# A change to a kernel

A Trainium2 kernel in raw Bass. Each change is traced through the code before it is run; then its result is given, and at the end why.

## The inputs

From the reference program:

~~~python
D_MODEL = 1024
BATCH = 1
SEQ = 1024
DEPTH = 1
MIX_WIDTH = D_MODEL // 2
HG_KEY_DIM = 128
HG_HEADS = MIX_WIDTH // HG_KEY_DIM
HG_VAL_DIM = MIX_WIDTH // HG_HEADS
HG_KEY_WIDTH = HG_HEADS * HG_KEY_DIM
HG_WIDTH = HG_HEADS * HG_VAL_DIM
HG_CHUNK = 64
DIFF_HEAD_DIM = 64
DIFF_HEADS = MIX_WIDTH // (2 * DIFF_HEAD_DIM)
DIFF_QK_WIDTH = DIFF_HEADS * 2 * DIFF_HEAD_DIM
DIFF_V_WIDTH = DIFF_HEADS * 2 * DIFF_HEAD_DIM
Q_BLOCK = 128
IN_WIDTH = 2 * HG_KEY_WIDTH + 2 * HG_WIDTH + 2 * DIFF_QK_WIDTH + 2 * DIFF_V_WIDTH + 2 * D_MODEL
RMS_EPS = 1e-6
kernel_name = "hybrid_hgrn2_diffattn_gated_block"
_drawn_inputs = setup_inputs
def setup_inputs(seed: int = 0) -> dict:
    key = jax.random.key(seed)
    ks = jax.random.split(key, 20)
    f32 = jnp.float32
    n = lambda k, shape, s: jax.random.normal(k, shape, f32) * s
    return {
        "x": n(ks[0], (BATCH, SEQ, D_MODEL), 1.0),
        "c": n(ks[1], (BATCH, D_MODEL), 1.0),
        "w_ada": n(ks[2], (DEPTH, D_MODEL, 3 * D_MODEL), D_MODEL ** -0.5),
        "b_ada": n(ks[3], (DEPTH, 3 * D_MODEL), 0.01),
        "g_pre": 1.0 + n(ks[4], (DEPTH, D_MODEL), 0.02),
        "g_post": 1.0 + n(ks[5], (DEPTH, D_MODEL), 0.02),
        "w_in": n(ks[6], (DEPTH, D_MODEL, IN_WIDTH), D_MODEL ** -0.5),
        "lb_logits": n(ks[7], (DEPTH + 1, HG_KEY_WIDTH), 0.5),
        "hg_norm_gain": 1.0 + n(ks[8], (DEPTH, HG_WIDTH), 0.02),
        "lambda_q1": n(ks[9], (DEPTH, DIFF_HEAD_DIM), 0.1),
        "lambda_k1": n(ks[10], (DEPTH, DIFF_HEAD_DIM), 0.1),
        "lambda_q2": n(ks[11], (DEPTH, DIFF_HEAD_DIM), 0.1),
        "lambda_k2": n(ks[12], (DEPTH, DIFF_HEAD_DIM), 0.1),
        "diff_norm_gain": 1.0 + n(ks[13], (DEPTH, DIFF_V_WIDTH), 0.02),
        "w_branch_a": n(ks[14], (DEPTH, HG_WIDTH, D_MODEL), HG_WIDTH ** -0.5),
        "w_branch_b": n(ks[15], (DEPTH, DIFF_V_WIDTH, D_MODEL), DIFF_V_WIDTH ** -0.5),
        "w_out": n(ks[16], (DEPTH, D_MODEL, D_MODEL), D_MODEL ** -0.5),
    }
def setup_inputs(seed=0):
    import zlib
    import numpy as np
    out = dict(_drawn_inputs(seed))
    spreads = {}
    factors = {'b_ada': 3.826,
     'g_pre': 3.243,
     'g_post': 13.595,
     'hg_norm_gain': 31.342,
     'lambda_q1': 27.691,
     'lambda_k1': 41.558,
     'lambda_k2': 37.352,
     'diff_norm_gain': 38.007,
     'lambda_q2': 8.0}
    for name, (base, spread) in spreads.items():
        noise = np.random.default_rng([zlib.crc32(name.encode()), seed]).standard_normal(out[name].shape)
        drawn = base * np.exp(spread * noise) if base else spread * noise
        out[name] = __import__('jax').numpy.asarray(drawn.astype(out[name].dtype))
    for name, factor in factors.items():
        out[name] = (out[name] * factor).astype(out[name].dtype)
    return out
~~~

## The kernel

This version passes the check below. Parts that the changes do not touch are left out, as marked.

~~~python
from contextlib import ExitStack
import numpy as np
import concourse.bass as bass
from concourse import mybir
ALU = mybir.AluOpType
ACT = mybir.ActivationFunctionType
AX_X = mybir.AxisListType.X
F32 = mybir.dt.float32
F32R = mybir.dt.float32r
I32 = mybir.dt.int32
P = 128
D = 1024
S = 1024
KT = D // P
NT = S // P
HALF = 512
HEADS = 4
# ... lines 18 to 32 left out
GROUPS = 4 * (HEADS + 2)
# ... lines 34 to 41 left out
def tile_of(g, j):
    r, pair = divmod(g, 4)
    if r < HEADS:
        return PAIRS[pair][j], r
    return ("ma" if r == HEADS else "mb"), 2 * pair + j
# ... lines 47 to 65 left out
ROUND_SLOTS = 2 * ROUND
ROWS = [7, 6, 5, 4, 3, 2, 1, 0]
QK_AT = [2, 7, 12, 17, 22, 27, 32, 36]
EXP_AT = [4, 9, 14, 19, 24, 29, 34, 37]
COMB_AT = [6, 11, 16, 21, 26, 31, 35, 39]
# ... lines 71 to 83 stand in the diff
SUM_LOW_AT = {17: M6, 21: M5, 26: M7, 30: M4}
EVICT_AT = {19: (2, 0), 23: (2, 1), 27: (3, 0), 29: (3, 1)}
SECOND = [2, 3, 4, 7, 0, 1, 5, 6]
PIECES = [(0, 2), (2, 4), (4, 8)]
def units(m):
    out = []
    for h in range(HEADS):
        s = m - ROUND_SLOTS * (h + 1)
        for name, at in (("dvt", DVT_AT), ("ssb", SSB_AT)):
            out += [(name, h, z) for z in range(2) if s == at[z]]
        for p, i in enumerate(ROWS):
            if s == PV_AT[p]:
                out.append(("pv", h, i))
            if s == QK_AT[p]:
                out.append(("qk", h, i))
            out += [("tr", h, 2 * i + half) for half, at in enumerate(TR_AT[p]) if s == at]
    for h in range(HEADS):
        s = m - ROUND_SLOTS * h
        if s in LEV_AT:
            out.append(("lev", h, LEV_AT.index(s)))
        for name, at in (("vt", VT_AT), ("kt", KT_AT), ("st", ST_AT), ("o", O_AT), ("ssa", SSA_AT)):
            out += [(name, h, z) for z in range(2) if s == at[z]]
    return out
def attention(m, at):
    return [(h, z) for h in range(HEADS) for z in range(len(at)) if m == ROUND_SLOTS * (h + 1) + at[z]]
def recurrence(m, at, first=None):
    return [(h, z) for h in range(HEADS) for z in range(len(at))
            if m == ROUND_SLOTS * h + (first if first and h == 0 else at)[z]]
ORDER = [u for m in range(SLOTS) for u in units(m)]
AT = {u: n for n, u in enumerate(ORDER)}
BANK_Y = {"ssa": "act", "pv": "act", "kt": "act", "o": "act", "lev": "dve", "st": "dve"}
BANK_X = {"tr": "act", "vt": "act", "dvt": "act", "ssb": "act"}
# ... lines 116 to 120 left out
    return before(u, [k for k, e in BANK_Y.items() if e == "act"])
def y_dve(u):
    return before(u, [k for k, e in BANK_Y.items() if e == "dve"])
# ... lines 124 to 131 left out
def build(nc, x, c, w_ada, b_ada, g_pre, g_post, w_in, lb_logits, hg_norm_gain, lambda_q1, lambda_k1,
          lambda_q2, lambda_k2, diff_norm_gain, w_branch_a, w_branch_b, w_out, out):
    ctx = ExitStack()
    with ctx:
        BLOCK = 4096
        START = SCRATCH + 128
        def block_at(name, at, n=1, dt=F32, shape=None):
            return nc.alloc_sbuf_tensor_at(name, shape or [P, int(n * 1024)], dt, offset=START + int(at * BLOCK))
# ... lines 140 to 155 left out
        snap_b = block_at("snap_b", 35.5, 0.5)
        q = block_at("q", 36)
        k = block_at("k", 37)
        f = block_at("f", 38)
# ... lines 160 to 165 stand in the diff
        gate_a = block_at("gate_a", 42)
        stage = block_at("stage", 43)
        dq = block_at("dq", 44)
        dk = block_at("dk", 45)
        va_tok = block_at("va_tok", 46)
        p0 = [block_at(f"p0_{n}", 47 + n) for n in range(2)]
        p1 = block_at("p1", 49)
        at = block_at("at", 50)
        gate_b = block_at("gate_b", 51)
# ... lines 175 to 180 stand in the diff
        acc_g = block_at("acc_g", 53)
        Y_AT = [36, 38, 40, 41, 43, 37, 39, 42]
        y = [block_at(f"y{m}", Y_AT[m]) for m in range(KT)]
        y_all = block_at("y_all", 44, 8)
        sb = [y_all[:, m * S:(m + 1) * S] for m in range(KT)]
        o_raw = [[block_at(f"o_raw{b}{h}", (0, 12)[b] + h) for h in range(HEADS)] for b in range(2)]
# ... lines 187 to 203 left out
        def small(name, n, dt=F32):
            t = nc.alloc_sbuf_tensor_at(name, [P, n], dt, offset=small_at[0])
            small_at[0] += 4 * ((n + 7) // 8 * 8)
            return t
# ... lines 208 to 213 stand in the diff
        def col(n):
            used[0] += n
            return cols[:, used[0] - n:used[0]]
        c_col, b_mod, b_gate = col(KT), col(2 * KT), col(KT)
        pre_col, post_col = col(KT), col(KT)
        gain_a, gain_b, lb_raw = col(HEADS), col(HEADS), col(2 * HEADS)
# ... lines 220 to 225 left out
        lb_diff, lb, one_less_lb = col(HEADS), col(HEADS), col(HEADS)
# ... lines 227 to 232 left out
        o_dram = [nc.dram_tensor(f"o_kept{b}", [HEADS, P, S], F32).ap() for b in "ab"]
        pj = [ctx.enter_context(nc.psum_tensor(f"pj{n}", [P, HALF], F32)) for n in range(2)]
        sp = ctx.enter_context(nc.psum_tensor("sp", [P, 2, 1024], F32))
        bx = ctx.enter_context(nc.psum_tensor("bx", [P, HALF], F32))
        by = ctx.enter_context(nc.psum_tensor("by", [P, HALF], F32))
        def sem(name):
            return ctx.enter_context(nc.semaphore(name))
# ... lines 240 to 245 left out
        s_const = sem("s_const")
        s_sigc = sem("s_sigc")
# ... lines 248 to 279 left out
        s_unit = {n: sem("s_u_" + n) for n in ("ssa", "pv", "tr", "ssb", "vt", "lev", "kt", "dvt", "st", "o", "br", "qk")}
# ... lines 281 to 283 left out
        s_max = sem("s_max")
        s_nm = sem("s_nm")
        s_exp = sem("s_exp")
        s_comb = sem("s_comb")
        s_upd = sem("s_upd")
# ... lines 289 to 294 stand in the diff
        s_obh = sem("s_obh")
        s_kept = [sem(f"s_kept{b}") for b in "ab"]
        s_or = [sem(f"s_or{b}") for b in "ab"]
        s_ohi = [sem(f"s_ohi{b}") for b in "ab"]
        s_olo = [sem(f"s_olo{b}") for b in "ab"]
# ... lines 300 to 322 left out
        nc_ok = nc.allow_non_contiguous_dma(reason="columns of small vectors")
        ctx.enter_context(nc_ok)
        block = ctx.enter_context(nc.Block())
        mod_bank = sp[:, 1, HALF:2 * HALF]
        br_banks = [by, bx, sp[:, 1, 0:HALF], sp[:, 1, HALF:2 * HALF]]
        first_banks = [[by[:, :], bx[:, :]], [pj[0][:, :], pj[1][:, :]],
                       [sp[:, 0, 0:HALF], sp[:, 0, HALF:2 * HALF]], [sp[:, 1, 0:HALF], mod_bank]]
        XT_BANKS = [0, 1, 2, 3, 4, 5, 6, 0, 4, 5, 6, 4, 5, 6, 4, 5]
        xt_bank = [[first_banks[j][th] for th in range(2) for j in range(4)][n] for n in XT_BANKS]
        def part(t, n):
            return t[:, n * HALF:(n + 1) * HALF]
# ... lines 334 to 339 left out
            v = y_all[:, :].rearrange("p (k n) -> p k n", k=KT)
            return v[:, 4 * kh:4 * kh + 4, (t + 4 * j) * P:(t + 4 * j + 1) * P]
        def in_four(t):
            return t.rearrange("p (k n) -> p k n", k=4)
        def y_free(eng, e):
# ... lines 345 to 351 stand in the diff
        @block.sync
        def _(sp_):
            def load_w(g):
                for m in range(4):
                    j, kh = divmod(m, 2)
# ... lines 357 to 360 left out
            def load_wb(m):
# ... lines 362 to 367 left out
                sp_.dma_start(wb_raw[m % 2][:, :].rearrange("p (k n) -> p k n", k=HEADS),
# ... lines 369 to 390 left out
            for g in range(2, GROUPS):
# ... lines 392 to 403 left out
                if pair == 3 and 1 <= r <= HEADS:
                    sp_.wait_ge(s_oah, 2 * r)
                    sp_.dma_start(o_dram[0][r - 1], oa[:, :]).then_inc(s_kept[0], 16)
                if pair == 1 and 2 <= r <= HEADS + 1:
                    sp_.wait_ge(s_obh, 2 * (r - 1))
                    sp_.dma_start(o_dram[1][r - 2], ob[:, :]).then_inc(s_kept[1], 16)
            for b in range(2):
                sp_.wait_ge(s_kept[b], 16 * HEADS)
# ... lines 412 to 415 left out
            for h in range(HEADS):
                sp_.dma_start(o_raw[0][h][:, :], o_dram[0][h]).then_inc(s_or[0], 16)
            sp_.wait_ge(s_proj, use(STEPS - PROD + M5) + 1)
            for h in range(HEADS):
                sp_.dma_start(o_raw[1][h][:, :], o_dram[1][h]).then_inc(s_or[1], 16)
            def load_wo(n, dst, kh, nh):
                src = w_out[0, kh * HALF:(kh + 1) * HALF, nh * HALF:(nh + 1) * HALF].rearrange("(k p) n -> p k n", p=P)
# ... lines 423 to 426 left out
            sp_.wait_ge(s_olo[0], HEADS)
            load_wo(0, b_raw[M1], 0, 0)
            for m in range(2, 2 * KT):
# ... lines 430 to 436 left out
                if m == 10:
                    sp_.wait_ge(s_unit["br"], 16)
# ... lines 439 to 450 left out
            sp_.dma_start(out_v[(NT - 1) * P:NT * P, HALF:D], part(last, 1)).then_inc(s_out[1], 16)
            sp_.wait_ge(s_fin, NT + 1)
            sp_.dma_start(out_v[(NT - 1) * P:NT * P, 0:HALF], part(last, 0)).then_inc(s_out[1], 16)
# ... lines 454 to 456 left out
        N_CONST = 10 + 2 + 6 + 6
        @block.gpsimd
        def _(pool):
            def select(view, pattern, base, mult, fill, op=ALU.is_ge):
                pool.affine_select(out=view, in_=view, compare_op=op, fill=fill, base=base,
                                   pattern=pattern, channel_multiplier=mult).then_inc(s_const, 1)
                done[0] += 1
            done = [0]
            for t, v in [(ident, 0.0), (causal, 0.0), (ones, 1.0)] + [(m, 1.0) for m in masks] + [(sc, 0.0)]:
                pool.memset(t[:, :], v).then_inc(s_const, 1)
                done[0] += 1
            pool.wait_ge(s_const, done[0])
# ... lines 469 to 472 left out
            pool.wait_ge(s_const, done[0])
# ... lines 474 to 487 left out
            def low(v, g, raw):
# ... lines 489 to 492 left out
                pool.tensor_tensor(w_lo[slot(v)][:, :], raw[:, :], w_hi[slot(v)][:, :].bitcast(F32),
                                   ALU.subtract).then_inc(s_wlo, 1)
# ... lines 495 to 498 left out
            def first_sum(g):
                for e in (0, 2):
                    pool.wait_ge(s_wq[g % 2][e], 16 * (g // 2 + 1))
                combine(w_raw[g % 2][2], w_raw[g % 2][0], w_raw[g % 2][2], ALU.subtract)
            def weights(g, m):
# ... lines 504 to 513 left out
                elif m == M6:
# ... lines 515 to 517 left out
                    combine(a12, a12, a22, ALU.subtract)
                    ring_free(v)
                    combine(s2, a22, a21, ALU.subtract)
# ... lines 521 to 540 left out
            def wb_low(m):
                z = m % 2
                if m < 2:
                    pool.wait_ge(s_kept[0], 16 * HEADS)
                pool.wait_ge(s_wbhi, m + 1)
                pool.tensor_tensor(wb_lo[z][:, :], wb_raw[z][:, :], wb_hi[z][:, :].bitcast(F32),
                                   ALU.subtract).then_inc(s_wblo, 1)
# ... lines 548 to 554 left out
            def low_y(v, raw):
                ring_free(v)
                pool.wait_ge(s_whj, act_highs(v) + 1)
                pool.tensor_tensor(in_four(w_lo[slot(v)][:, :]), raw, in_four(w_hi[slot(v)][:, :].bitcast(F32)),
                                   ALU.subtract).then_inc(s_wlo, 1)
            s2 = in_four(y_sum[:, :])
            for t in range(PAIRS_OUT):
# ... lines 562 to 566 left out
                if t == 0:
                    pool.wait_ge(s_ysum, 2 * KT)
                    combine_y(a12, a12, a22, ALU.subtract)
                    low_y(v + M6, s2)
                else:
# ... lines 572 to 574 left out
                    combine_y(a12, a12, a22, ALU.subtract)
# ... lines 576 to 581 left out
        def _(pe):
            def unit(u):
# ... lines 584 to 592 left out
                if name == "qk":
# ... lines 594 to 599 left out
                    for c0 in range(0, w, HALF):
                        c1_ = min(c0 + HALF, w)
                        for m in range(2):
# ... lines 603 to 605 left out
                            if c1_ == w:
                                last.then_inc(s_unit["qk"], 1)
                    return
                if name == "tr":
                    i, half = divmod(n, 2)
                    pe.wait_ge(s_comb, row_no(h, i) + 1)
                    for kk in range(4 * half, min(i + 1, 4 * half + 4)):
                        last = pe.transpose(bx[:, (kk % 4) * P:(kk % 4 + 1) * P], p0[i % 2][:, kk * P:(kk + 1) * P],
                                            ident[:, :])
                elif name == "pv":
                    i = n
                    pe.wait_ge(s_xa, x_act(("tr", h, 2 * i + (i >= 4))) + 1)
                    for kk in range(i + 1):
                        last = pe.matmul(by[:, 0:P], va_tok[:, kk * P:(kk + 1) * P], at[:, kk * P:(kk + 1) * P],
                                         start=(kk == 0), stop=(kk == i))
                elif name in ("vt", "dvt"):
# ... lines 622 to 625 left out
                    for kk in range(4):
                        cc = 4 * n + kk
                        last = pe.transpose(bx[:, kk * P:(kk + 1) * P], stage[:, cc * P:(cc + 1) * P], ident[:, :])
                elif name == "lev":
# ... lines 630 to 636 left out
                    for cc in range(NT):
                        for z in range(2):
                            zs = slice(cc * P + 64 * z, cc * P + 64 * z + 64)
                            zp = slice(64 * z, 64 * z + 64)
                            if n == 0:
                                last = pe.matmul(by[zp, cc * 64:(cc + 1) * 64], k[:, zs], q[:, zs], start=True, stop=True)
                            elif n < 7:
                                qv = q[:, zs].rearrange("p (b s j) -> p b s j", s=2, j=LEVELS[n - 1])[:, :, 1, :]
                                last = pe.matmul(by[zp, cc * 32:(cc + 1) * 32], k[:, zs], qv, start=True, stop=True)
                            elif z == 0:
                                last = pe.matmul(by[zp, cc * 64:(cc + 1) * 64], k[:, zs],
                                                 q[:, cc * P + 64:(cc + 1) * P], start=True, stop=True)
                elif name == "kt":
                    pe.wait_ge(s_upd, 8 * h + 8)
                    for kk in range(4):
                        cc = 4 * n + kk
                        last = pe.transpose(by[:, kk * P:(kk + 1) * P], k[:, cc * P:(cc + 1) * P], ident[:, :])
                elif name == "st":
                    pe.wait_ge(s_ya, y_act(("kt", h, n)) + 1)
                    for cc in range(4 * n, min(4 * n + 4, NT - 1)):
                        cs = slice(cc * P, (cc + 1) * P)
                        last = pe.matmul(by[:, (cc % 4) * P:(cc % 4 + 1) * P], kt[:, cs], v_tok[:, cs], start=True, stop=True)
                elif name == "o":
                    pe.wait_ge(s_yd, y_dve(("st", h, 1)) + 1)
                    for cc in range(4 * n, 4 * n + 4):
                        cs = slice(cc * P, (cc + 1) * P)
                        dst = by[:, (cc % 4) * P:(cc % 4 + 1) * P]
                        last = pe.matmul(dst, v_tok[:, cs], sc[:, cs], start=True, stop=(cc == 0))
# ... lines 665 to 675 stand in the diff
            pe.transpose(mod_bank[:, 0:VECS], vec_rows[0:VECS, :], ident[0:VECS, 0:VECS]).then_inc(s_vect, 1)
            def x_block(n):
                half, kk = divmod(n, KT)
                if n == 0:
# ... lines 680 to 690 left out
            def mod_columns(p):
# ... lines 692 to 695 left out
                for z in range(2):
                    for e in range(a, b):
                        c0 = 2 * P * a + z * P * (b - a) + P * (e - a)
                        last = pe.matmul(mod_bank[:, KT * z + e:KT * z + e + 1], acc[:, c0:c0 + P], ones[:, 0:1],
# ... lines 700 to 712 left out
            pe.wait_ge(s_const, N_CONST)
# ... lines 714 to 716 left out
            for _ in range(2):
                pe.matmul(first_banks[3][0], ident[:, :], sc[:, 0:HALF], start=True, stop=True)
# ... lines 719 to 782 left out
            for m in range(4 * PROD, SLOTS):
                if m == 53:
                    pe.wait_ge(s_agd, KT)
                    for e in range(KT):
                        last = pe.matmul(bx[:, e:e + 1], acc_g[:, e * P:(e + 1) * P], ones[:, 0:1], start=True, stop=True)
# ... lines 788 to 793 left out
            def branch(n):
# ... lines 795 to 803 left out
                elif n < 4:
                    pe.wait_ge(s_exp, 2 * NT * HEADS)
# ... lines 806 to 808 left out
                for h in range(HEADS):
                    pe.wait_ge(s_olo[b], h + 1)
                    hs = slice(h * P, (h + 1) * P)
                    os_ = slice(h * S + half * HALF, h * S + (half + 1) * HALF)
                    pe.matmul(bank[:, :], wb_hi[z][:, hs], o_hi[b][:, os_], start=(h == 0), stop=False)
                    pe.matmul(bank[:, :], wb_hi[z][:, hs], o_lo[b][:, os_], start=False, stop=False)
                    last = pe.matmul(bank[:, :], wb_lo[z][:, hs], o_hi[b][:, os_], start=False, stop=(h == HEADS - 1))
                last.then_inc(s_unit["br"], 1)
# ... lines 817 to 829 left out
        def _(act):
# ... lines 831 to 845 left out
            def scale_x(t):
                x_t = x_in[:, t * D:(t + 1) * D]
                act.activation(x_t, x_t, ACT.Copy, scale=r_x[:, t:t + 1]).then_inc(s_xnb, 1)
            def x_out(n):
                half, kk = divmod(n, KT)
                act.wait_ge(s_xtr, n + 1)
                act.activation(part(xq[kk // 4][half], kk % 4), xt_bank[n], ACT.Copy).then_inc(s_xt, 1)
# ... lines 853 to 859 left out
            def block_high(e):
                kh, th, kk = e // 8, e // 4 % 2, e % 4
                act.wait_ge(s_b, e + 1)
                act.activation(part(b_hi[HI_OF[kh][th]], kk), part(xq[kh][th], kk), ACT.Copy).then_inc(s_bh, 1)
# ... lines 864 to 866 left out
                    affine(e)
                    block_high(e - 1)
                block_high(e1 - 1)
            square(0)
# ... lines 871 to 876 stand in the diff
            square(2)
            square(3)
            root(0)
            for t in range(4, NT):
# ... lines 881 to 905 left out
            def first_out(j, th):
# ... lines 907 to 910 left out
                act.activation(part((f, q, stage, gate_a)[j], th), first_banks[j][th], ACT.Copy).then_inc(s_pja, 1)
            def sum_high(m, raw):
                act.activation(b_hi[m][:, :], raw[:, :], ACT.Copy).then_inc(s_bhi[m], 1)
            def event(n):
# ... lines 915 to 920 left out
                if m == M1:
                    if g > 2:
                        act.wait_ge(s_pjd, dve_reads(n - PROD + M7 - M1))
                    act.activation(snap_a[:, :], bank[:, :], ACT.Copy).then_inc(s_pja, 1)
                elif m == M6:
                    if g > 2:
                        act.wait_ge(s_pjd, dve_reads(n - PROD + M3 - M6))
                    act.activation(snap_b[:, :], bank[:, :], ACT.Copy).then_inc(s_pja, 1)
                elif m == M5:
                    act.wait_ge(s_pjd, dve_reads(n + M2 - M5))
                    act.activation(snap_a[:, :], bank[:, :], ACT.Copy).then_inc(s_pja, 1)
                elif g >= GROUPS:
# ... lines 933 to 936 left out
                    act.activation(part(rows_o[t % 2][1], 0), bank[:, :], ACT.Copy).then_inc(s_pja, 1)
                else:
                    name, e = tile_of(g, 1)
                    dst = home(g, 1, 0)
                    if name == "q":
                        act.wait_ge(s_unit["o"], 2 * r)
                    elif name == "hg" and r:
                        act.wait_ge(s_oah, 2 * r)
                    elif name == "dq" and r:
                        act.wait_ge(s_unit["qk"], 16 * r)
# ... lines 947 to 954 left out
                    elif name == "mb":
                        act.wait_ge(s_obh, 2 * HEADS)
                    act.activation(dst, bank[:, :], ACT.Sigmoid if name == "mb" else ACT.Copy).then_inc(s_pja, 1)
            gates = [0]
            def gate_sig(gate, half):
                if gates[0]:
                    act.wait_ge(s_gm, gates[0])
                act.activation(sig[:, :], part(gate, half), ACT.Sigmoid).then_inc(s_gs, 1)
                gates[0] += 1
            def forget(r, half):
                if r:
                    act.wait_ge(s_unit["ssa"], 2 * r)
# ... lines 967 to 980 left out
                act.activation(part(k, half), part(k, half), ACT.Copy, scale=one_less_lb[:, r:r + 1])
# ... lines 982 to 989 left out
            def weight_high(n):
# ... lines 991 to 1004 left out
                act.activation(w_hi[slot(v)][:, :], raw[:, :], ACT.Copy).then_inc(s_whj, 1)
            def exps(h, i):
# ... lines 1007 to 1009 left out
                act.activation(nm[:, 2 * (i % 2):2 * (i % 2) + 2], mx[:, 0:2], ACT.Copy, scale=-0.125).then_inc(s_nm, 1)
                act.wait_ge(s_nm, no + 1)
                for m in range(2):
                    if m == 0 and no >= 2:
                        act.wait_ge(s_unit["tr"], tr_count(no - 1))
                    if m == 1 and no > 0:
                        act.wait_ge(s_comb, no)
                    dst = p0[i % 2] if m == 0 else p1
                    act.activation(dst[:, 0:w], sp[:, m, 0:w], ACT.Exp, bias=nm[:, 2 * (i % 2) + m:2 * (i % 2) + m + 1],
                                   scale=0.125, accum_out=den[:, 2 * (i % 2) + m:2 * (i % 2) + m + 1]).then_inc(s_exp, 1)
            def unit(u):
                name, h, n = u
                if name == "tr":
                    i, half = divmod(n, 2)
                    w = min(4, i + 1 - 4 * half) * P
                    act.wait_ge(s_unit["tr"], before(u, ["tr"]) + 1)
                    if half == 0 and row_no(h, i) > 0:
                        act.wait_ge(s_unit["pv"], row_no(h, i))
                    act.activation(at[:, half * HALF:half * HALF + w], bx[:, 0:w], ACT.Copy).then_inc(s_xa, 1)
                elif name == "pv":
                    act.wait_ge(s_unit["pv"], row_no(h, n) + 1)
                    if n == ROWS[0] and h:
                        act.wait_ge(s_kept[1], 16 * h)
# ... lines 1033 to 1038 stand in the diff
                    if h == 0:
                        act.wait_ge(s_t3, 1)
                    act.activation(part(va_tok, n), bx[:, :], ACT.Copy).then_inc(s_xa, 1)
                elif name == "kt":
                    act.wait_ge(s_unit["kt"], 2 * h + n + 1)
                    act.activation(part(kt, n), by[:, :], ACT.Copy).then_inc(s_ya, 1)
                elif name == "o":
                    act.wait_ge(s_unit["o"], 2 * h + n + 1)
                    if n == 0 and h:
                        act.wait_ge(s_kept[0], 16 * h)
                    act.activation(part(oa, n), by[:, :], ACT.Copy).then_inc(s_ya, 1)
                elif name == "ssa":
                    act.wait_ge(s_unit["ssa"], 2 * h + n + 1)
                    act.activation(part(rms, n), by[:, :], ACT.Copy, scale=UP * RS / P, bias=EPS * RS).then_inc(s_ya, 1)
                elif name == "ssb":
                    act.wait_ge(s_unit["ssb"], 2 * h + n + 1)
                    if n:
                        act.wait_ge(s_obh, 2 * h + 1)
                    act.activation(sig[:, :], bx[:, :], ACT.Copy, scale=UP * RS / P, bias=EPS * RS).then_inc(s_xa, 1)
            def o_high(b):
                act.wait_ge(s_or[b], 16 * HEADS)
                act.wait_ge(s_proj, use(STEPS - PROD + (M2 if b == 0 else M7)) + 1)
                for h in range(HEADS):
                    act.activation(o_hi[b][:, h * S:(h + 1) * S], o_raw[b][h][:, :], ACT.Copy).then_inc(s_ohi[b], 1)
            def wb_high(m):
                z = m % 2
                act.wait_ge(s_wb[z], 16 * (m // 2 + 1))
                if m >= 2:
                    act.wait_ge(s_unit["br"], 2 * (m - 1))
                act.activation(wb_hi[z][:, :], wb_raw[z][:, :], ACT.Copy).then_inc(s_wbhi, 1)
# ... lines 1069 to 1072 left out
            for m in range(2 * PROD, SLOTS + 2):
                n, z = divmod(m, 2)
                for h, e in attention(m, ROOTB_AT):
                    act.wait_ge(s_rvb, 2 * h + e + 1)
                    act.activation(sig[:, :], sig[:, :], ACT.Sqrt).then_inc(s_rtb, 1)
# ... lines 1078 to 1086 left out
                for h, e in recurrence(m, GATEA_AT, GATEA_0):
# ... lines 1088 to 1096 left out
                for h, e in attention(m, GATEB_AT):
# ... lines 1098 to 1105 left out
                for h, e in recurrence(m, F_AT):
                    forget(h, e)
                g, x = divmod(n, PROD)
                if z == 1 and x == 0 and g > 4 * (HEADS + 1):
                    for p, j, half in ((M2, 0, 0), (M7, 1, 1), (M3, 0, 1)):
                        merge_gate(g - 1, p, j, half)
                if z == 1 and x in (1, 2, 3, 4) and 4 * (HEADS + 1) <= g < GROUPS:
                    merge_gate(g - 4, *((M2, 0, 0), (M4, 1, 0), (M7, 1, 1), (M3, 0, 1))[x - 1])
                for h, p in attention(m, EXP_AT):
                    exps(h, ROWS[p])
# ... lines 1116 to 1121 stand in the diff
                for h, e in attention(m, SQB_AT):
# ... lines 1123 to 1128 stand in the diff
                        act.wait_ge(s_t2, 4)
                    elif e == M5:
                        act.wait_ge(s_t1, 4)
                    elif e == M7:
# ... lines 1133 to 1145 left out
            def y_high(n):
# ... lines 1147 to 1160 left out
                act.activation(in_four(w_hi[slot(v)][:, :]), raw, ACT.Copy).then_inc(s_whj, 1)
            for n in range(4 * KT):
                if n % 2 == 0 and 2 <= n < 4 * KT - 2:
                    wb_high(n // 2 + 1)
                if n == 6:
                    act.wait_ge(s_olo[0], HEADS)
                    act.wait_ge(s_wo[0], 16)
                    sum_high(M1, b_raw[M1])
                if n == 10:
                    act.wait_ge(s_olo[1], HEADS)
                    act.wait_ge(s_t1, 5)
                    sum_high(M5, b_raw[M5])
                if n == 18:
                    act.wait_ge(s_t2, 5)
                    act.wait_ge(s_unit["br"], 16)
                    sum_high(M6, b_raw[M4])
                    act.wait_ge(s_gb, 1)
                    act.activation(gp_row[:, 0:HALF], pj[0][:, :], ACT.Copy)
                    act.activation(gp_row[:, HALF:D], pj[1][:, :], ACT.Copy).then_inc(s_gpr, 1)
# ... lines 1180 to 1182 left out
                if n == 24:
                    act.activation(t_o, ones[:, 0:1], ACT.Sqrt)
                if n == 26:
                    act.wait_ge(s_t3, 2)
                    act.activation(m7_hi[:, :], m7_raw[:, :], ACT.Copy).then_inc(s_bhi[M7], 1)
# ... lines 1188 to 1198 left out
            act.wait_ge(s_unit["br"], 4 * KT)
# ... lines 1200 to 1225 left out
        def _(dve):
# ... lines 1227 to 1234 left out
            dve.tensor_tensor(lb_diff, lb_raw[:, 0:HEADS], lb_raw[:, HEADS:2 * HEADS], ALU.subtract).then_inc(s_lb, 1)
            dve.wait_ge(s_sigc, 1)
# ... lines 1237 to 1266 left out
            def block_low(e):
# ... lines 1268 to 1270 left out
                dve.tensor_tensor(part(b_lo[m], kk), part(xq[kh][th], kk), part(b_hi[m], kk).bitcast(F32),
                                  ALU.subtract).then_inc(s_bl, 1)
# ... lines 1273 to 1305 left out
            for kk in range(4):
                dve.tensor_tensor(part(b_raw[M5], kk), part(xq[0][1], kk), part(xq[0][0], kk), ALU.subtract).then_inc(s_t1, 1)
# ... lines 1308 to 1311 left out
            for kk in range(4):
                dve.tensor_tensor(part(b_raw[M6], kk), part(xq[1][1], kk), part(b_raw[M5], kk), ALU.subtract).then_inc(s_t2, 1)
            dve.wait_ge(s_t2, 4)
            dve.tensor_tensor(b_raw[M4][:, :], xq[1][0][:, :], b_raw[M6][:, :], ALU.subtract).then_inc(s_t4, 1)
            dve.wait_ge(s_proj, 4)
            dve.tensor_tensor(b_raw[M7][:, :], xq[1][1][:, :], xq[0][1][:, :], ALU.subtract).then_inc(s_t3, 1)
            def sum_low(m, raw):
# ... lines 1319 to 1325 stand in the diff
                r = g // 4
                if m not in ADDED:
                    return
                j, half = {M2: (0, 0), M7: (1, 1), M3: (0, 1)}[m]
                snap = snap_b if m == M3 else snap_a
# ... lines 1331 to 1340 left out
                if name == "f":
                    dve.wait_ge(s_unit["st"], 2 * r)
                elif name == "q":
                    dve.wait_ge(s_unit["o"], 2 * r)
                elif name == "i" and r:
                    dve.wait_ge(s_unit["dvt"], 2 * r)
                elif name == "i":
                    dve.wait_ge(s_blo[M6], 1)
                elif name == "dv":
                    dve.wait_ge(s_unit["vt"], 2 * (r + 1))
                elif name == "dq" and r:
                    dve.wait_ge(s_unit["qk"], 16 * (r - 1) + 8)
                elif name == "dk" and r:
                    dve.wait_ge(s_unit["qk"], 16 * r)
# ... lines 1355 to 1364 left out
                elif name == "mb":
                    dve.wait_ge(s_obh, 2 * HEADS)
# ... lines 1367 to 1370 left out
            def gate_mul(gate, half):
                gates[0] += 1
                dve.wait_ge(s_gs, gates[0])
                dve.tensor_tensor(part(gate, half), part(gate, half), sig[:, :], ALU.mult).then_inc(s_gm, 1)
# ... lines 1375 to 1383 left out
            def unit(u):
                name, h, n = u
                if name == "qk":
                    i, w = n, (n + 1) * P
                    no = row_no(h, i)
                    dve.wait_ge(s_unit["qk"], 2 * no + 2)
# ... lines 1390 to 1393 left out
                elif name == "lev":
                    dve.wait_ge(s_unit["lev"], 8 * h + n + 1)
                    if n == 0:
                        if h:
                            dve.wait_ge(s_unit["o"], 2 * h)
                        for z in range(2):
                            zp = slice(64 * z, 64 * z + 64)
                            dst = sc[zp, :].rearrange("p (c t) -> p c t", c=NT)[:, :, 64 * z:64 * z + 64]
                            src = by[zp, :].rearrange("p (c t) -> p c t", c=NT)
# ... lines 1403 to 1406 left out
                    else:
# ... lines 1408 to 1413 left out
                        if g == 64:
                            dst = sc[0:64, :].rearrange("p (c s j) -> p c s j", c=NT, s=2)[:, :, 1, :]
                            ins = dve.tensor_copy(dst, by[0:64, :].rearrange("p (c j) -> p c j", c=NT))
                        else:
                            for z in range(2):
# ... lines 1419 to 1421 left out
                                src = by[zp, 0:NT * 32].rearrange("p (c b j) -> p c b j", c=NT, j=g)
                                ins = dve.copy_predicated(dst, mask.to_broadcast([64, NT, 32 // g, g]), src)
                        ins.then_inc(s_yd, 1)
                        pairs = fs[g].rearrange("p (b s) -> p b s", s=2)
                        then(dve.tensor_tensor(fs[2 * g], pairs[:, :, 0], pairs[:, :, 1], ALU.mult))
                elif name == "st":
# ... lines 1428 to 1433 stand in the diff
                        dst, src = st[:, cc * P:(cc + 1) * P], by[:, (cc % 4) * P:(cc % 4 + 1) * P]
                        if cc == 0:
                            ins = dve.tensor_copy(dst, src)
                        else:
                            ins = dve.scalar_tensor_tensor(out=dst, in0=st[:, (cc - 1) * P:cc * P], scalar=f128_[:, cc:cc + 1],
# ... lines 1439 to 1446 left out
            def clip_b(h, e):
                dve.wait_ge(s_ya, y_act(("pv", h, 0 if e else 4)) + 1)
# ... lines 1449 to 1452 left out
                dve.tensor_scalar((sig, p1)[e][:, 0:HALF], part(ob, 1 - e), BIG, -BIG, ALU.min, ALU.max).then_inc(s_clipb, 1)
# ... lines 1454 to 1456 left out
            def combine(h, i):
# ... lines 1458 to 1460 left out
                then(dve.tensor_scalar(p1[:, 0:w], p1[:, 0:w], rden[:, 1:2], neg_lam, ALU.mult, ALU.mult))
                dve.scalar_tensor_tensor(out=p0[i % 2][:, 0:w], in0=p0[i % 2][:, 0:w], scalar=rden[:, 0:1], in1=p1[:, 0:w],
# ... lines 1463 to 1466 left out
            def o_low(b):
                for h in range(HEADS):
# ... lines 1469 to 1472 left out
                    dve.tensor_tensor(o_lo[b][:, cut], o_raw[b][h][:, :], o_hi[b][:, cut].bitcast(F32),
                                      ALU.subtract).then_inc(s_olo[b], 1)
            for m in range(2 * PROD, SLOTS + 2):
# ... lines 1476 to 1478 left out
                for h, e in attention(m, FINB_AT):
                    dve.wait_ge(s_rtb, 2 * h + e + 1)
                    half = 1 - e
                    finish(part(ob, half), sig[:, :], gain_b[:, h:h + 1], part(gate_b, half), s_obh)
                for h, p in attention(m, COMB_AT):
                    combine(h, ROWS[p])
                for h, e in recurrence(m, MULA_AT, MULA_0):
                    gate_mul(gate_a, 1 - e)
                for h, e in attention(m, MULB_AT):
                    gate_mul(gate_b, 1 - e)
                if m < SLOTS:
                    for u in units(m):
# ... lines 1491 to 1496 stand in the diff
                for h, e in recurrence(m, FINA_AT):
                    dve.wait_ge(s_rta, 2 * h + e + 1)
                    finish(part(oa, e), part(rms, e), gain_a[:, h:h + 1], part(gate_a, e), s_oah)
                for h, e in attention(m, CLIPB_AT):
                    clip_b(h, e)
                for h, e in attention(m, OVERB_AT):
                    dve.wait_ge(s_xa, x_act(("ssb", h, e)) + 1)
                    over(sig[:, :], s_rvb)
# ... lines 1505 to 1521 left out
                if m == 61:
                    dve.wait_ge(s_lame, 1)
                    then(dve.tensor_tensor(neg_lam, lam_exp[:, 1:2], lam_exp[:, 0:1], ALU.subtract))
                    then(dve.tensor_scalar(neg_lam, neg_lam, -LAM_INIT, None, ALU.add))
                if m == 54:
                    dve.wait_ge(s_gps, 1)
                    then(dve.tensor_tensor(gate_col, bx[:, 0:KT], b_gate, ALU.add))
# ... lines 1529 to 1532 left out
            def combine_w(m, a, b, done):
                dve.tensor_tensor(b_raw[m][:, :], a[:, :], b[:, :], ALU.subtract).then_inc(done, 1)
            def low_w(m, raw, done):
                dve.wait_ge(s_bhi[m], done)
                dve.tensor_tensor(b_lo[m][:, :], raw[:, :], b_hi[m][:, :].bitcast(F32), ALU.subtract).then_inc(s_blo[m], 1)
            b11, b12, b21, b22 = [y_tile(j, kh, 0) for j in range(2) for kh in range(2)]
            s2 = in_four(y_sum[:, :])
            for n in range(4 * KT):
# ... lines 1541 to 1549 left out
                dve.wait_ge(s_unit["br"], n + 1)
# ... lines 1551 to 1557 left out
                if n == 6:
                    dve.wait_ge(s_olo[1], HEADS)
# ... lines 1560 to 1581 left out
                if n == 24:
                    dve.wait_ge(s_ysum, KT)
                    dve.tensor_tensor(m7_raw[:, :], wo_22[:, :], wo_12[:, :], ALU.subtract).then_inc(s_t3, 1)
                if n == 27:
                    dve.wait_ge(s_bhi[M7], 2)
                    dve.tensor_tensor(m7_lo[:, :], m7_raw[:, :], m7_hi[:, :].bitcast(F32), ALU.subtract).then_inc(s_blo[M7], 1)
                if n == 28:
                    dve.wait_ge(s_ysum, KT + 4)
                    dve.tensor_tensor(b21, b11, b21, ALU.subtract).then_inc(s_dsum, 1)
                if n == 29:
                    low_w(M4, b_raw[M4], 2)
                if n == 30:
                    dve.wait_ge(s_dsum, 1)
                    dve.wait_ge(s_ysum, 2 * KT - 2)
                    dve.tensor_tensor(s2[:, 0:2, :], b22[:, 0:2, :], b21[:, 0:2, :], ALU.subtract).then_inc(s_dsum, 1)
                    dve.tensor_tensor(s2[:, 3:4, :], b22[:, 3:4, :], b21[:, 3:4, :], ALU.subtract).then_inc(s_dsum, 1)
            dve.wait_ge(s_ysum, 2 * KT)
            dve.tensor_tensor(s2[:, 2:3, :], b22[:, 2:3, :], b21[:, 2:3, :], ALU.subtract).then_inc(s_dsum, 1)
# ... lines 1600 to 1618 left out
            def sums_y(t):
                a11, a12, a21, a22 = [y_tile(j, kh, t) for j in range(2) for kh in range(2)]
                dve.tensor_tensor(a21, a11, a21, ALU.subtract).then_inc(s_dsum, 1)
                dve.wait_ge(s_dsum, 2 * t + 4)
                dve.wait_ge(s_wlo, use(STEPS + PROD * (t - 1) + M6) + 1)
                dve.tensor_tensor(s2, a22, a21, ALU.subtract).then_inc(s_dsum, 1)
# ... lines 1625 to 1663 left out
def kernel(**inputs):
# ... lines 1665 to 1668 left out
    for name in _INS:
        a = np.ascontiguousarray(inputs[name])
        arrays[f"in_{name}"] = a
        args.append(nc.dram_tensor(f"in_{name}", a.shape, mybir.dt.from_np(a.dtype), kind="ExternalInput").ap())
# ... lines 1673 to 1676 left out
~~~

## The check

Each version is built for the chip and then run in the instruction-level simulator with its race detector on. The run must end, and the outputs must be finite and agree with the reference within bounds. A version can fail by a data race, a semaphore race, a deadlock, NaN or inf, wrong values, a read of memory that it has not written, or a refusal by the build. The simulator fills memory that was never written with NaN and refuses most reads of bytes that still belong to an earlier tile.

## Change 1, to the kernel above

~~~diff
--- before.py
+++ after.py
@@ -71,13 +71,14 @@
 TR_AT = [(8, 9), (13, 14), (18, 19), (23, 24), (28,), (33,), (37,), (41,)]
 PV_AT = [11, 16, 21, 26, 30, 35, 39, 43]
 DVT_AT = (0, 3)
-SSB_AT = (34, 50)
+SSB_AT = (35, 50)
+SQL_A_AT, SQL_B_AT = (61, 62), (33, 48)
 CLIPB_AT, SQB_AT, OVERB_AT, ROOTB_AT, FINB_AT = (30, 45), (31, 46), (42, 51), (45, 53), (46, 54)
 GATEB_AT, MULB_AT = (10, 13), (11, 14)
 F_AT = (10, 13)
 LEV_AT = [18, 23, 28, 32, 37, 41, 45, 48]
-VT_AT, KT_AT, ST_AT, O_AT, SSA_AT = (21, 26), (50, 51), (53, 54), (56, 57), (61, 63)
-CLIPA_AT, SQA_AT, OVERA_AT, ROOTA_AT, FINA_AT = (58, 59), (59, 60), (63, 70), (73, 73), (75, 76)
+VT_AT, KT_AT, ST_AT, O_AT, SSA_AT = (21, 26), (50, 51), (53, 54), (56, 57), (62, 64)
+CLIPA_AT, SQA_AT, OVERA_AT, ROOTA_AT, FINA_AT = (58, 59), (59, 60), (65, 70), (73, 73), (75, 76)
 GATEA_AT, MULA_AT = (25, 28), (26, 29)
 GATEA_0, MULA_0 = (30, 33), (31, 34)
 SUM_HIGH_AT = {16: M6, 20: M5, 24: M7, 28: M4}
@@ -160,6 +161,8 @@
         kt = block_at("kt", 38)
         sc = block_at("sc", 39)
         v_tok = block_at("v_tok", 40)
+        sqa_hi = block_at("sqa_hi", 40, 1, F32R)
+        sqa_lo = block_at("sqa_lo", 37, 1, F32R)
         f2 = block_at("f2", 41, 0.5)
         st = block_at("st", 41)
         rms = block_at("rms", 41)
@@ -175,6 +178,9 @@
         oa = block_at("oa", 52)
         ob = block_at("ob", 53)
         sig = block_at("sig", 54, 0.5)
+        sqb_hi = [[block_at("sqb_hi", 41.5, 0.5, F32R)] * 2] * (HEADS - 1)
+        sqb_hi.append([block_at(f"sqb_hi_last{e}", (39, 50)[e], 0.5, F32R) for e in range(2)])
+        sqb_lo = [block_at("sqb_lo0", 54, 0.5, F32R), block_at("sqb_lo1", 49, 0.5, F32R)]
         vec_rows = block_at("vec_rows", 52, 1, F32, [P, P])
         lam_in = block_at("lam_in", 52.5, 0.5, F32, [P, 4, 64])
         ada_g = [block_at(f"ada_g{n}", 47 + n) for n in range(4)]
@@ -208,6 +214,7 @@
         ident = small("ident", P)
         causal = small("causal", P)
         ones = small("ones", P)
+        ones_r = small("ones_r", P, F32R)
         cols = small("cols", 256)
         masks = [small(f"mask{n}", 64) for n in range(len(LEVELS) - 1)]
         used = [0]
@@ -289,6 +296,8 @@
         s_sqb = sem("s_sqb")
         s_clipa, s_clipb = sem("s_clipa"), sem("s_clipb")
         s_sqa = sem("s_sqa")
+        s_sqah, s_sqal = sem("s_sqah"), sem("s_sqal")
+        s_sqbh, s_sqbl = sem("s_sqbh"), sem("s_sqbl")
         s_rva, s_rvb = sem("s_rva"), sem("s_rvb")
         s_rta, s_rtb = sem("s_rta"), sem("s_rtb")
         s_oah = sem("s_oah")
@@ -345,7 +354,9 @@
             eng.wait_ge(s_unit["o"], 2 * HEADS)
             if e == 4:
                 eng.wait_ge(s_unit["dvt"], 2 * HEADS)
-            elif e == 5:
+            elif e == 6:
+                eng.wait_ge(s_unit["ssb"], 2 * HEADS - 1)
+            elif e in (2, 5):
                 eng.wait_ge(s_unit["ssa"], 2 * HEADS)
             elif e in (3, 7):
                 eng.wait_ge(s_oah, 2 * HEADS)
@@ -665,11 +676,13 @@
                         if cc > 0:
                             last = pe.matmul(dst, st[:, (cc - 1) * P:cc * P], q[:, cs], start=False, stop=True)
                 elif name == "ssa":
-                    pe.wait_ge(s_sqa, 2 * h + n + 1)
-                    last = pe.matmul(by[:, :], ones[:, :], k[:, n * HALF:(n + 1) * HALF], start=True, stop=True)
+                    pe.wait_ge(s_sqal, 2 * h + n + 1)
+                    pe.matmul(by[:, :], ones_r[:, :], part(sqa_hi, n), start=True, stop=False)
+                    last = pe.matmul(by[:, :], ones_r[:, :], part(sqa_lo, n), start=False, stop=True)
                 elif name == "ssb":
-                    pe.wait_ge(s_sqb, 2 * h + n + 1)
-                    last = pe.matmul(bx[:, :], ones[:, :], (sig, p1)[n][:, 0:HALF], start=True, stop=True)
+                    pe.wait_ge(s_sqbl, 2 * h + n + 1)
+                    pe.matmul(bx[:, :], ones_r[:, :], sqb_hi[h][n][:, :], start=True, stop=False)
+                    last = pe.matmul(bx[:, :], ones_r[:, :], sqb_lo[n][:, :], start=False, stop=True)
                 last.then_inc(s_unit[name], 1)
             pe.wait_ge(s_const, N_IDENT)
             pe.wait_ge(s_small, 7 * 16)
@@ -871,6 +884,8 @@
             square(1)
             act.wait_ge(s_vec, 1)
             act.activation(c_sig, c_col, ACT.Sigmoid).then_inc(s_sigc, 1)
+            act.wait_ge(s_const, N_CONST)
+            act.activation(ones_r[:, :], ones[:, :], ACT.Copy).then_inc(s_sigc, 1)
             act.wait_ge(s_lb, 1)
             act.activation(lb, lb_diff, ACT.Sigmoid).then_inc(s_sigc, 1)
             act.activation(one_less_lb, lb_diff, ACT.Sigmoid, scale=-1.0).then_inc(s_sigc, 1)
@@ -1033,6 +1048,8 @@
                     act.activation(ob[:, n * P:(n + 1) * P], by[:, 0:P], ACT.Copy).then_inc(s_ya, 1)
                 elif name == "vt":
                     act.wait_ge(s_unit["vt"], 2 * h + n + 1)
+                    if h:
+                        act.wait_ge(s_unit["ssa"], 2 * h)
                     act.activation(part(v_tok, n), bx[:, :], ACT.Copy).then_inc(s_xa, 1)
                 elif name == "dvt":
                     act.wait_ge(s_unit["dvt"], 2 * h + n + 1)
@@ -1116,6 +1133,9 @@
                 for h, e in recurrence(m, SQA_AT):
                     act.wait_ge(s_clipa, 2 * h + e + 1)
                     act.activation(part(k, e), part(k, e), ACT.Square, scale=DOWN).then_inc(s_sqa, 1)
+                    act.wait_ge(s_unit["o"], 2 * h + 2)
+                    act.wait_ge(s_sqa, 2 * h + e + 1)
+                    act.activation(part(sqa_hi, e), part(k, e), ACT.Copy).then_inc(s_sqah, 1)
                 for h, e in recurrence(m, ROOTA_AT):
                     act.wait_ge(s_rva, 2 * h + e + 1)
                     act.activation(part(rms, e), part(rms, e), ACT.Sqrt).then_inc(s_rta, 1)
@@ -1123,6 +1143,14 @@
                     act.wait_ge(s_clipb, 2 * h + e + 1)
                     t = (sig, p1)[e][:, 0:HALF]
                     act.activation(t, t, ACT.Square, scale=DOWN).then_inc(s_sqb, 1)
+                    if e == 0 and h < HEADS - 1:
+                        act.wait_ge(s_rta, 2 * h + 2)
+                    if h == HEADS - 1:
+                        act.wait_ge(s_unit["pv" if e else "o"], (NT if e else 2) * HEADS)
+                    elif e:
+                        act.wait_ge(s_unit["ssb"], 2 * h + 1)
+                    act.wait_ge(s_sqb, 2 * h + e + 1)
+                    act.activation(sqb_hi[h][e][:, :], t, ACT.Copy).then_inc(s_sqbh, 1)
                 if m in SUM_HIGH_AT:
                     e = SUM_HIGH_AT[m]
                     if e == M6:
@@ -1319,7 +1347,7 @@
                 dve.wait_ge(s_bhi[m], 1)
                 dve.tensor_tensor(b_lo[m][:, :], raw[:, :], b_hi[m][:, :].bitcast(F32), ALU.subtract).then_inc(s_blo[m], 1)
             dve.wait_ge(s_gain, 1)
-            dve.wait_ge(s_sigc, 3)
+            dve.wait_ge(s_sigc, 4)
             dve.wait_ge(s_const, N_CONST)
             def event(n):
                 g, m = divmod(n, PROD)
@@ -1428,6 +1456,8 @@
                     dve.wait_ge(s_unit["st"], 2 * h + n + 1)
                     if n == 0:
                         dve.wait_ge(s_upd, 8 * h + 8)
+                        if h:
+                            dve.wait_ge(s_unit["ssb"], 2 * h)
                     else:
                         dve.wait_ge(s_yd, y_dve(("st", h, 0)) + 1)
                     for cc in range(4 * n, min(4 * n + 4, NT - 1)):
@@ -1491,6 +1521,13 @@
                         unit(u)
                 for h, e in recurrence(m, CLIPA_AT):
                     clip_a(h, e)
+                for h, e in recurrence(m, SQL_A_AT):
+                    dve.wait_ge(s_sqah, 2 * h + e + 1)
+                    dve.tensor_tensor(part(sqa_lo, e), part(k, e), part(sqa_hi, e).bitcast(F32), ALU.subtract).then_inc(s_sqal, 1)
+                for h, e in attention(m, SQL_B_AT):
+                    dve.wait_ge(s_sqbh, 2 * h + e + 1)
+                    dve.tensor_tensor(sqb_lo[e][:, :], (sig, p1)[e][:, 0:HALF], sqb_hi[h][e][:, :].bitcast(F32),
+                                      ALU.subtract).then_inc(s_sqbl, 1)
                 for h, e in recurrence(m, OVERA_AT):
                     dve.wait_ge(s_ya, y_act(("ssa", h, e)) + 1)
                     over(part(rms, e), s_rva)
~~~

### Trace

1. Hunks in order.
- Slots: `SSB_AT` first entry 34→35, `SSA_AT` (61,63)→(62,64), `OVERA_AT` first entry 63→65, new `SQL_A_AT` and `SQL_B_AT`.
- SBUF: `sqa_hi` at block 40 (`v_tok`), `sqa_lo` at 37 (`k`). `sqb_hi` at 41.5 for heads 0 to 2, at 39 (`sc`) and 50 (`at`) for head 3. `sqb_lo` at 54 (`sig`) and 49 (`p1`). `ones_r` is 512 new bytes.
- Semaphores: `s_sqah`, `s_sqal`, `s_sqbh`, `s_sqbl`.
- `y_free`: new waits for e = 6 and e = 2.
- PE: `ssa` and `ssb` become two F32R matmuls each, into `by` and `bx`.
- ACT: `ones_r` copy, the `vt` wait, and the high copies after each square.
- DVE: `s_sigc` 3→4, the `st` wait, and the low subtractions.

2. Clock. `PROD` is 7 by the names M1 to M7, and a head has four groups, so a round is 56 slots. The printed schedule fits: attention ends at 54. Attention head h and recurrence head h+1 share local slot s; recurrence head h at 62 is attention head h at s = 6.

3. `ones_r`. ACT waits `s_const` at `N_CONST`, so `ones` is written before the copy. The increments on `s_sigc` are now c_sig 1, ones_r 2, lb 3, one_less_lb 4. DVE's wait for 1 still means c_sig, and its last wait is 4. Does PE ever read `ones_r` too early? PE waits `s_sqal`, which DVE raises only after passing `s_sigc` 4. That orders it. The output tile is F32R, and both matmul operands are F32R, so no type is mixed.

4. `sqa_hi` over `v_tok`. The last readers are the `o` matmuls at 56 and 57. ACT at 59 executes `act.wait_ge(s_unit["o"], 2 * h + 2)`: 2 for h = 0, 8 for h = 3, both halves. The next writer is the `vt` copy at s = 21, which waits `s_unit["ssa"]` at 2h: for h = 1 that is 2, both sums of head 0. Closed on both sides.

5. `sqa_lo` over `k`. DVE reads `part(k, e)` and writes the same addresses, element for element, after `s_sqah`, hence after ACT's square and copy. With equal fp32 widths there is no shift between source and destination. PE reads after `s_sqal`. The next writer of `k`, `forget`, waits `ssa` at 2r; head 0's sums are at 62 and 64, `F_AT` of head 1 at 66. ACT's read after its own square has `act.wait_ge(s_sqa, 2 * h + e + 1)`, which the same-engine read needs.

6. `sqb_hi` at 41.5 is the second half of `rms` and `st`. For head 0, `rms` half 1 is written by `ssa` at s = 8, rooted at 17, read by `finish` at 20. ACT writes `sqb_hi` at s = 31. Does `s_rta` at 2h+2 cover DVE's read in `finish`? It covers only the root. But the same ACT passage first waits `s_clipb`, raised by DVE's `clip_b` at 30, which follows `finish` at 20 on DVE's strict FIFO queue. The read is over by then.
The other edge: `st` of head h+1 is written at s = 53 and now waits `ssb` at 2h in its own numbering, both sums of the earlier attention head. `f2` fills 41 to 41.5 only. Homes of the smaller level products are in omitted lines and cannot be checked.

7. One buffer for both halves. For h < 3 and e = 1, ACT waits `ssb` at 2h+1, so PE and, through `s_sqbl`, DVE have finished with the first half. For h = 3, the first half goes to block 39 after `o` reaches 8 (slot 225; ACT is at 255). The second goes to block 50 after `pv` reaches 32; the last `pv` is at s = 43, ACT at 46. Both waits are reachable.

8. `sqb_lo` in `sig` and `p1`. Subtraction at s = 33, matmul at 35, then ACT writes `sig` after `s_unit["ssb"]`. Does a gate sigmoid fall between? `GATEB_AT` is 10 and 13, `GATEA_AT` 25 and 28, and head 0's 30 and 33 belong to the recurrence before attention begins. None intervenes. `p1` is rewritten by the next head's `exps`, after ACT has waited for the second `ssb`.

9. The late tiles. `y[2]` is block 40 and `y[5]` block 37; both wait `ssa` 8, last at slot 232. `y[6]` is block 39 and waits `ssb` 7, slot 259. Tile `ma` 6 belongs to group 19, from slot 266, and tile 2 to group 17, from slot 238, so PE has issued the needed units first. `y[3]` at 41 never meets head 3's square. `sb` at block 50 is behind `s_obh` 8.

10. Deadlock. Chain for `ssa`: clip 58, square and copy 59, low 61, PE 62, over 65. Second half: 59, 60, 62, 64, 70. Chain for `ssb`: 30, 31, 33, 35, over 42; then 45, 46, 48, 50, over 51. The wait of e = 1 on `ssb` 2h+1 at 46 looks back to 35. DVE's `st` wait at 53 looks back to PE at 50. Every printed wait points to an earlier slot.

11. Banks and counters. `by` sees `o` at s = 1, `ssa` at 6 and 8, `pv` at 11; `bx` sees `tr` at 33, `ssb` at 35, `tr` at 37. The counts come from `ORDER`, rebuilt from the tables, so the bank waits follow the shift. Each sum starts with `start=True` and continues in the same bank with no other unit between: 512 fp32, one full bank, as the Trainium skill's PSUM page allows. Each new semaphore has one producing engine, rising by one.

12. Values and space. The high part plus the remainder carry the square, and 1.0 is exact in the reduced format, so the sum keeps near fp32 accuracy. `ones_r` adds 512 bytes per partition; the start value is omitted, so no total can be formed.

13. Forecast. The riskiest new access is the write of `sqb_hi` over `rms` at 41.5; `s_rta`, `s_clipb` and the new `ssb` wait in `st` close it on the printed lines. What remains is the omitted homes of the small level products. The version is expected to pass.

Verdict before the run: it passes the check (chance of passing: 82 in 100).

### Result

The version passed the check.

## Why change 1 passed

A near version read memory that it had not written, or went out of bounds:

~~~text
RuntimeError: Attempt to read data for sbuf tensor y3_159 (id: 116) accessed memory that's potentially conflicting with
  - sqb_hi_146 (line 140, 
~~~

From that version to this one:

~~~diff
--- before.py
+++ after.py
@@ -179,5 +179,6 @@
         ob = block_at("ob", 53)
         sig = block_at("sig", 54, 0.5)
-        sqb_hi = block_at("sqb_hi", 41.5, 0.5, F32R)
+        sqb_hi = [[block_at("sqb_hi", 41.5, 0.5, F32R)] * 2] * (HEADS - 1)
+        sqb_hi.append([block_at(f"sqb_hi_last{e}", (39, 50)[e], 0.5, F32R) for e in range(2)])
         sqb_lo = [block_at("sqb_lo0", 54, 0.5, F32R), block_at("sqb_lo1", 49, 0.5, F32R)]
         vec_rows = block_at("vec_rows", 52, 1, F32, [P, P])
@@ -354,4 +355,6 @@
             if e == 4:
                 eng.wait_ge(s_unit["dvt"], 2 * HEADS)
+            elif e == 6:
+                eng.wait_ge(s_unit["ssb"], 2 * HEADS - 1)
             elif e in (2, 5):
                 eng.wait_ge(s_unit["ssa"], 2 * HEADS)
@@ -679,5 +682,5 @@
                 elif name == "ssb":
                     pe.wait_ge(s_sqbl, 2 * h + n + 1)
-                    pe.matmul(bx[:, :], ones_r[:, :], sqb_hi[:, :], start=True, stop=False)
+                    pe.matmul(bx[:, :], ones_r[:, :], sqb_hi[h][n][:, :], start=True, stop=False)
                     last = pe.matmul(bx[:, :], ones_r[:, :], sqb_lo[n][:, :], start=False, stop=True)
                 last.then_inc(s_unit[name], 1)
@@ -1143,8 +1146,10 @@
                     if e == 0 and h < HEADS - 1:
                         act.wait_ge(s_rta, 2 * h + 2)
-                    if e:
+                    if h == HEADS - 1:
+                        act.wait_ge(s_unit["pv" if e else "o"], (NT if e else 2) * HEADS)
+                    elif e:
                         act.wait_ge(s_unit["ssb"], 2 * h + 1)
                     act.wait_ge(s_sqb, 2 * h + e + 1)
-                    act.activation(sqb_hi[:, :], t, ACT.Copy).then_inc(s_sqbh, 1)
+                    act.activation(sqb_hi[h][e][:, :], t, ACT.Copy).then_inc(s_sqbh, 1)
                 if m in SUM_HIGH_AT:
                     e = SUM_HIGH_AT[m]
@@ -1522,5 +1527,5 @@
                 for h, e in attention(m, SQL_B_AT):
                     dve.wait_ge(s_sqbh, 2 * h + e + 1)
-                    dve.tensor_tensor(sqb_lo[e][:, :], (sig, p1)[e][:, 0:HALF], sqb_hi[:, :].bitcast(F32),
+                    dve.tensor_tensor(sqb_lo[e][:, :], (sig, p1)[e][:, 0:HALF], sqb_hi[h][e][:, :].bitcast(F32),
                                       ALU.subtract).then_inc(s_sqbl, 1)
                 for h, e in recurrence(m, OVERA_AT):
~~~

The easiest place to break was the end of the last head, where attention squares overlap the late `ma` tiles. `Y_AT` puts `y[3]` at block 41, so it covers 41.5. Tile 3 belongs to group 17, slots 238 to 251, and its `y_free` wait is `s_oah` at 8, which DVE's `finish` raises at slot 244. Head 3's first attention square runs at slot 224 + 31 = 255.

In the near version that square's high part still went to the single `sqb_hi` at 41.5, inside a tile already in use. Its message names exactly that pair: a read of `y3` meeting bytes of `sqb_hi`. No `y_free` wait covered it.

Here `sqb_hi.append([block_at(f"sqb_hi_last{e}", (39, 50)[e], 0.5, F32R) for e in range(2)])` moves head 3 away. Block 39 is free of `sc` once `s_unit["o"]` is 8 (slot 225). Its next owner, `y[6]`, now waits `s_unit["ssb"]` at 7 (slot 259), before group 19 begins at 266. Block 50 waits for `pv` at 32, and `sb[6]` comes behind `s_obh` at 8.

The deciding rule comes from the message and the check's own statement: the simulator refuses most reads of a tile's bytes while they belong to another tile.

On a chip. No chip run of this version is shown, and a pass in the simulator leaves that open.

The trace in hindsight. The forecast was right. Steps 7 and 9 decided it: the waits on `o` 8, `pv` 32 and `ssb` 7, with slots 225, 255, 259 and 266, recount correctly. Step 9's "`y[3]` at 41 never meets head 3's square" is true, but gives no reason. The reason is the addresses: head 3's high parts go to blocks 39 and 50. The slots alone do not part them, since tile 3 is produced in slots 238 to 251 and is already in use at 255. Step 13 ranked the `rms` overlap as riskiest, while the near version broke at head 3's tile.

Step 10 is false in "Every printed wait points to an earlier slot": DVE's `lev` handler waits `8 * h + n + 1`, which PE reaches in the same slot, 18 for the first. That makes no cycle.

Steps 6 and 12 rested on omitted homes and sizes; the pass settles both for this check.

To carry over. When a scratch buffer is reused for every head, take the last head separately: compare its write slot with the slots of the late tiles that take over the same block, and check that each such tile's free-wait covers the scratch's last reader.
